# A change to a kernel

A Trainium2 kernel in raw Bass. Each change is traced through the code before it is run; then its result is given, and at the end why.

## The inputs

From the reference program:

~~~python
D_MODEL = 2048
BATCH = 1
SEQ = 256
DEPTH = 1
CHUNK = 64
HG_HEADS = 8
HG_DK = 128
HG_DV = 128
HG_WIDTH = HG_HEADS * HG_DV
AT_HEADS = 16
AT_DH = 64
AT_WIDTH = AT_HEADS * AT_DH
LEFT_CHUNKS = 8
BAND = (LEFT_CHUNKS + 1) * CHUNK
REL_CLIP = 256
N_REL = 2 * REL_CLIP + 1
D_FF = 4 * D_MODEL
N_BRANCH = 2
EPS = 1e-6
D_IN = 4 * HG_WIDTH + 3 * AT_WIDTH + N_BRANCH * D_MODEL
SPLIT_POINTS = (HG_WIDTH, 2 * HG_WIDTH, 3 * HG_WIDTH, 4 * HG_WIDTH,
                4 * HG_WIDTH + AT_WIDTH, 4 * HG_WIDTH + 2 * AT_WIDTH, 4 * HG_WIDTH + 3 * AT_WIDTH)
GRID_W = 64
GM_GROUPS = 8
GM_HEAD = 128
GM_WIDTH = GM_GROUPS * GM_HEAD
CHUNK_2 = 128
NA_HEADS = 16
NA_HEAD_DIM = 64
NA_WIDTH = NA_HEADS * NA_HEAD_DIM
NA_KR = 8
NA_KC = 16
IN_COLS = 2 * GM_WIDTH + 3 * NA_WIDTH + N_BRANCH * D_MODEL
D_FF_2 = 5504
CONV_W = 3
RMS_EPS = 1e-6
LN_EPS = 1e-5
NEG_INF = -1e30
_drawn_inputs = setup_inputs
def setup_inputs(seed=0):
    out = dict(first_inputs(seed))
    for name, value in second_inputs(seed + 1).items():
        if name != "x":
            out[name + "_2"] = value
    return out
def setup_inputs(seed=0):
    import zlib
    import numpy as np
    out = dict(_drawn_inputs(seed))
    spreads = {}
    factors = {'hg_norm_w': 6.794,
     'rel_bias': 5.947,
     'norm_mix_w': 4.459,
     'gm_ln_b_2': 8.0,
     'conv_b_2': 8.0,
     'norm_mlp_w': 8.0}
    for name, (base, spread) in spreads.items():
        noise = np.random.default_rng([zlib.crc32(name.encode()), seed]).standard_normal(out[name].shape)
        drawn = base * np.exp(spread * noise) if base else spread * noise
        out[name] = __import__('jax').numpy.asarray(drawn.astype(out[name].dtype))
    for name, factor in factors.items():
        out[name] = (out[name] * factor).astype(out[name].dtype)
    return out
~~~

## The kernel

This version passes the check below. Parts that the changes do not touch are left out, as marked.

~~~python
from contextlib import ExitStack
import concourse.bass as bass
import numpy as np
from concourse import mybir
F32 = mybir.dt.float32
F32R = mybir.dt.float32r
BF16 = mybir.dt.bfloat16
ALU = mybir.AluOpType
ACT = mybir.ActivationFunctionType
AX_X = mybir.AxisListType.X
ds = bass.ds
P = 128
T = 256
NT = T // P
D = 2048
KD = D // P
# ... lines 17 to 24 left out
MASKED = -3.0e38
RMS_EPS = 1e-6
LN_EPS = 1e-5
NREL_COLS = 384
# ... lines 29 to 34 left out
class Phase:
    def __init__(self, name, before, iters, blocks, tiles, crosses, shapes=None):
# ... lines 37 to 50 left out
    def cross(self, i, c):
        return self.cbase + self.crosses * i + c
# ... lines 53 to 97 left out
    out, before = {}, None
    for name, iters, blocks, tiles, crosses, shapes in plan:
        before = out[name] = Phase(name, before, iters, blocks, tiles, crosses, shapes)
# ... lines 101 to 111 left out
):
    ph = phases()
    last_phase = ph["ffn2last"]
    with ExitStack() as ctx:
# ... lines 116 to 127 left out
        G = sb("G", [P, 2 * KD, T])
# ... lines 129 to 138 left out
        work = sb("work", [P, 9, T + 2])
        cross = sb("cross", [P, 2, T])
        rs = sb("rs", [P, T])
# ... lines 142 to 146 left out
        AT = sb("AT", [P, 3, P])
# ... lines 148 to 152 left out
        bias = sb("bias", [P, 2, NREL_COLS])
# ... lines 154 to 158 left out
        eps_rms, eps_ln, hgw = small[:, 0:1], small[:, 1:2], small[:, 2:3]
        lbc, omlb, fm2 = small[:, 8:16], small[:, 16:24], small[:, 24:40]
        lbt = small[:, 40:64]
        def wk(n):
            return work[:, n, 0:T]
# ... lines 164 to 181 left out
        hi_done, lo_ready, w_used = sem("hi_done"), sem("lo_ready"), sem("w_used")
        acc_free, cross_ready = sem("acc_free"), sem("cross_ready")
# ... lines 184 to 191 left out
        def S(name):
            if name not in names:
                names[name] = sem(name)
            return names[name]
# ... lines 196 to 198 left out
        def _(sp):
# ... lines 200 to 210 left out
            def side(name, i, b):
                if name == "heads1" and b == 6:
                    offset = i * (2 * N_REL) + 1
                    sp.wait_ge(S("scores_read1"), i * 2)
                    sp.dma_start(bias[:, :, :], bass.AP(tensor=rel_bias.tensor, offset=offset,
                                                        ap=[[1, P], [N_REL, 2], [1, NREL_COLS]])).then_inc(S("bias1_in"), 16)
# ... lines 217 to 244 left out
        def _(pe):
# ... lines 246 to 267 left out
            def bank_free(p, i, t):
                pe.wait_ge(acc_free, p.tile(i, t) - 1 + TILE_CREDIT)
            def rms_sum(source=0, dst=psS):
                nc.tensor.matmul(dst[:, 0:T], ones[:, :], sqacc[:, source, :], start=True, stop=True).then_inc(stat_done, 1)
# ... lines 272 to 284 left out
            def transpose_pair(src, wait_name, full_name, read=None):
                def job(i):
                    if read is not None:
                        pe.wait_ge(S(read), i + 1)
                    pe.wait_ge(S(wait_name), i + 1)
                    for a in range(NT):
                        done = nc.tensor.transpose(psT[:, a * P:(a + 1) * P], src[:, a * P:(a + 1) * P], ident[:, :])
                    done.then_inc(S(full_name), 1)
                return job
            def decays(k):
                a, h = divmod(k, 2)
                def job(i):
                    if k == 0:
                        pe.wait_ge(S("lg_lo_ready"), i + 1)
                    else:
                        pe.wait_ge(S("decay_exp"), i * 4 + k)
                    rhs = sums[:, 4 * h + a:4 * h + a + 4, :]
                    nc.tensor.matmul(psE[:, :], lg_hi[:, a, :], rhs, start=True, stop=False)
                    nc.tensor.matmul(psE[:, :], lg_lo[:, a, :], rhs, start=False, stop=True).then_inc(S("decay_full"), 1)
                return job
            def pair_products(k):
                a, h = divmod(k, 2)
                def job(i):
                    pe.wait_ge(S("qE_ready"), i * 4 + k + 1)
                    pe.wait_ge(S("kE_ready"), i * 4 + k + 1)
                    if k:
                        pe.wait_ge(S("psA_read"), i * 4 + k)
                    for l in range(4):
                        if (k, l) in ((0, 0), (3, 3)):
                            lhsT, rhs = wk(1)[:, a * P:(a + 1) * P], wk(2)[:, a * P:(a + 1) * P]
                        else:
                            lhsT, rhs = HS[:, 2, l, :], HS[:, 1, l, :]
                        done = nc.tensor.matmul(psA[:, l * P:(l + 1) * P], lhsT, rhs, start=True, stop=True)
                    done.then_inc(S("pairs_full"), 1)
                return job
            def tile_pairs(i):
                pe.wait_ge(S("psA_read"), i * 4 + 4)
                nc.tensor.matmul(psA[:, 0:P], kTop[:, :], HS[:, 1, 3, :], start=True, stop=True).then_inc(S("top_full"), 1)
            def scan_out(i):
                pe.wait_ge(S("AT_ready"), i + 1)
                pe.wait_ge(S("top_copied"), i + 1)
                pe.wait_ge(S("v_ready"), i + 1)
# ... lines 327 to 329 left out
            def scan_rms(i):
# ... lines 331 to 345 left out
            def prob_transposes(h, x):
                parts = [(0, 0), (0, 1), (1, 1)] if x == 1 else [(0, 0), (0, 1), (1, 0), (1, 1)]
                def job(i):
                    pe.wait_ge(S(f"probs_ready{x}"), i * 2 + 2)
                    pe.wait_ge(S(f"av_ready{x}") if h == 0 else S(f"pT_ready{x}"), i + 1 if h == 0 else i * 2 + 1)
                    for n, (k, q) in enumerate(parts):
                        done = nc.tensor.transpose(psT[:, n * P:(n + 1) * P], probs[:, q, h, k * P:(k + 1) * P], ident[:, :])
                    done.then_inc(S(f"pT_full{x}"), 1)
                return job
            def attend(h, x):
                def job(i):
                    pe.wait_ge(S(f"pT_ready{x}"), i * 2 + h + 1)
                    dst = psS[64 * h:64 * h + 64, :]
                    nc.tensor.matmul(dst[:, 0:T], av_nat[:, 0, 64 * h:64 * h + 64], pT[:, 0:2, :],
                                     start=True, stop=False, skip_group_check=True)
                    if x == 1:
                        done = nc.tensor.matmul(dst[:, P:T], av_nat[:, 1, 64 * h:64 * h + 64], pT[:, 2, :],
                                                start=False, stop=True, skip_group_check=True)
                    else:
                        done = nc.tensor.matmul(dst[:, 0:T], av_nat[:, 1, 64 * h:64 * h + 64], pT[:, 2:4, :],
                                                start=False, stop=True, skip_group_check=True)
# ... lines 367 to 385 stand in the diff
                    pe.wait_ge(sq_added, KD)
# ... lines 387 to 392 left out
            def branches(name):
# ... lines 394 to 396 left out
                for i in range(p.iters):
                    for b in range(p.blocks):
                        pe.wait_ge(acc_free, p.tile(i, b) - 3 + TILE_CREDIT)
                        if b < 2:
                            pe.wait_ge(acc_free, p.tbase - 1 + b + TILE_CREDIT)
# ... lines 402 to 416 left out
            def ffn_bank_free(p, i, t):
                back = 1 if p.name.endswith("first") and t < 4 else 3
                pe.wait_ge(acc_free, p.tile(i, t) - back + TILE_CREDIT)
            def ffn(name, i, X, A, ready, finish=None, operand=None, sums=0):
                p, tile, waited = ph[name], 0, set()
                for b, s in enumerate(FFN[name]):
# ... lines 423 to 433 left out
                    if s.group not in waited:
                        pe.wait_ge(ready, made(name, i, s.group) + nk)
                        waited.add(s.group)
# ... lines 437 to 459 left out
            for t in range(HEADS):
                pe.wait_ge(S("gv_ready"), t + 1)
                done = nc.tensor.matmul(psT[:, 0:T], ones[:, :], G[:, 24 + t, :], start=t == 0, stop=t == HEADS - 1)
# ... lines 463 to 467 left out
            def mix(i):
                pe.wait_ge(S("vn_ready"), i + 1)
                for n in range(NT):
                    done = nc.tensor.matmul(psA[:, n * P:(n + 1) * P], v_nat[:, n, :],
                                            HS[:, 0:2, :, :].rearrange("p a b c -> p (a b c)")[:, ds(i * P, P)],
                                            start=True, stop=True)
                done.then_inc(S("mix_full"), 1)
            after2 = {
# ... lines 476 to 480 left out
                13: [prob_transposes(0, 2)],
                14: [attend(0, 2), prob_transposes(1, 2)],
                15: [attend(1, 2)],
# ... lines 484 to 503 left out
            pe.wait_ge(S("sqf_added"), KD)
# ... lines 505 to 510 stand in the diff
            act.dma_start(cols[:, :], columns).then_inc(v_in, 16)
            act.dma_start(Gf[:, 4736:4736 + 9 * P], range_sums).then_inc(S("sums_in"), 16)
            act.dma_start(ident[:, :], identity).then_inc(c_in, 16)
            act.dma_start(hgw, hg_norm).then_inc(S("hgw_in"), 16)
            act.dma_start(Gf[:, 5888:5888 + 9 * P], pair_masks).then_inc(S("masks_in"), 16)
            act.dma_start(convc[:, :, :].rearrange("p t j -> p (t j)"), conv_columns).then_inc(S("conv_in"), 16)
            def round_block(p, i, b):
# ... lines 518 to 522 left out
                if p.block(i, c) >= RAW + SLOTS:
                    act.wait_ge(w_used, p.block(i, b) + 1)
# ... lines 525 to 531 stand in the diff
            p = ph["heads1"]
            act.wait_ge(S("eps_set"), 4)
            act.wait_ge(v_in, 16)
            for j in range(KD):
# ... lines 536 to 538 left out
                    act.wait_ge(sq_added, j - 5)
                act.activation(wk(3 + j % 6), hT[:, j, :], ACT.Square).then_inc(sq_ready, 1)
# ... lines 541 to 546 stand in the diff
                act.wait_ge(S("lb_max"), 1)
                act.activation(lbt[:, 0:16], lbt[:, 0:16], ACT.Exp).then_inc(S("lb_exp"), 1)
            def round_sums():
                act.wait_ge(S("sums_in"), 16)
                link(act.activation(sums[:, :, :].rearrange("p a b -> p (a b)"), Gf[:, 4736:4736 + 9 * P], ACT.Copy))
            def round_masks():
                act.wait_ge(S("masks_in"), 16)
                link(act.activation(masks[:, :, :].rearrange("p a b -> p (a b)"), Gf[:, 5888:5888 + 9 * P], ACT.Copy))
            def sigmoid_of(n, wait_name, done_name, i):
                act.wait_ge(S(wait_name), i + 1)
                act.activation(wk(4), wk(n), ACT.Sigmoid).then_inc(S(done_name), 1)
            def softmax_exp(a, nk, x, i):
                act.wait_ge(S(f"max_ready{x}"), i * 2 + a + 1)
                for h in range(2):
                    ins = act.activation(probs[:, a, h, 0:nk], probs[:, a, h, 0:nk], ACT.Exp,
                                         bias=soft[:, 1, a, h:h + 1], accum_out=soft[:, 2, a, h:h + 1])
                    ins.then_inc(S(f"exp_done{x}"), 1)
            def evac_pT(h, x, i):
                n = 3 if x == 1 else 4
                act.wait_ge(S(f"pT_full{x}"), i * 2 + h + 1)
                if h == 1:
                    act.wait_ge(S(f"attended{x}"), i * 2 + 1)
                act.activation(pT[:, 0:n, :], psT[:, 0:n * P], ACT.Copy).then_inc(S(f"pT_ready{x}"), 1)
            def high_of_attention(x, i, X):
                act.wait_ge(S(f"attended{x}"), i * 2 + 2)
                act.activation(X[:, ds(i + HEADS, 1), 0:T], psS[:, 0:T].rearrange("p (a t) -> p a t", a=1),
                               ACT.Copy).then_inc(S(f"ybh_ready{x}"), 1)
            for i in range(p.iters):
                for b in range(p.blocks):
# ... lines 576 to 581 left out
                        first_stat()
                    if i == 0 and b == 5:
# ... lines 584 to 603 stand in the diff
                            act.wait_ge(S("kE_ready"), i * 4 + k)
                        act.activation(HS[:, 0, :, :], psE[:, :], ACT.Exp).then_inc(S("decay_exp"), 1)
# ... lines 606 to 631 stand in the diff
            def free_cross(p, i, t):
# ... lines 633 to 638 stand in the diff
                        round_block(p, i, b)
                        gate = G[:, ds(gate_of(i, b), 1), :]
                        act.activation(gate, gate, ACT.Sigmoid).then_inc(S(f"gates_ready{x}"), 1)
                        free_cross(p, i, b)
                        copy_cross(p, i, b, b, four_banks[b % 4])
                        for j in mixed_before(b, p.blocks):
                            act.wait_ge(S(f"mz_ready{x}"), i * 8 + j + 1)
                            act.activation(X[:, ds(i * 8 + j, 1), 0:T], work[:, 2 * (j % 2):2 * (j % 2) + 1, 0:T], ACT.Copy)\
                               .then_inc(S(f"mh_ready{x}"), 1)
            def operand_tile(n, X, j, wcol, p, i, t):
                act.wait_ge(acc_free, p.tile(i, t) + 1 + TILE_CREDIT)
                act.wait_ge(sq_added, n)
                act.activation(sqb[:, 0:1, :], hT[:, ds(j, 1), :], ACT.Square).then_inc(sq_ready, 1)
                act.activation(X[:, ds(j, 1), 0:T], hT[:, ds(j, 1), :], ACT.Copy, scale=wcol).then_inc(uh_ready, 1)
            def out_projection(name, X, n0, c0):
                p = ph[name]
                for i in range(p.iters):
                    for b in range(p.blocks):
                        round_block(p, i, b)
                        if b % 2:
                            j = i * 8 + b // 2
# ... lines 660 to 665 stand in the diff
                operand_tile(2 * KD + j, XY, j, fm2[:, j:j + 1], p, 0, j)
                if j:
# ... lines 668 to 670 left out
            def ffn1(name, i):
                p, tile, c = ph[name], 0, 0
                for b, s in enumerate(FFN[name]):
                    round_block(p, i, b)
                    if s.kind == "up" and s.half:
# ... lines 676 to 679 left out
                        act.activation(XU[:, ring_half(s.group, s.t), 0:T], wk(1), ACT.Copy).then_inc(S("act1_hi"), 1)
# ... lines 681 to 683 left out
                    tile += s.half if s.kind == "up" else 1
            ffn1("ffn1first", 0)
# ... lines 686 to 691 stand in the diff
            act.activation(rs1[:, :], rs[:, :], ACT.Exp, scale=-0.5).then_inc(S("rs1_ready"), 1)
# ... lines 693 to 698 stand in the diff
                if b % 2:
                    t = b // 2
# ... lines 701 to 706 stand in the diff
            for i in range(p.iters):
                for b in range(p.blocks):
                    round_block(p, i, b)
# ... lines 710 to 718 stand in the diff
                    if b == 6:
                        act.wait_ge(S("ya_z2"), i + 1)
                        act.activation(XU[:, ds(i, 1), 0:T], work[:, 1:2, 0:T], ACT.Copy).then_inc(S("yah_ready2"), 1)
                    if b == 8:
                        act.wait_ge(S("avT_full2"), i + 1)
                        act.activation(av_nat[:, :, :], psT[:, 0:T], ACT.Copy).then_inc(S("av_ready2"), 1)
                    if b == 7:
                        softmax_exp(0, T, 2, i)
                    if b == 9:
                        softmax_exp(1, T, 2, i)
                    if b == 13:
                        evac_pT(0, 2, i)
                    if b == 14:
                        evac_pT(1, 2, i)
                    if b == 15:
# ... lines 734 to 739 stand in the diff
                act.wait_ge(acc_free, p.tile(0, j) + 1 + TILE_CREDIT)
                if j >= 2:
                    act.wait_ge(S("outT_full"), j - 1)
                act.activation(sqb[:, j % 2, :], hT[:, j, :], ACT.Copy,
# ... lines 744 to 747 left out
            def ffn2(name, i):
                p, tile, c = ph[name], 0, 0
                for b, s in enumerate(FFN[name]):
                    round_block(p, i, b)
                    if b and complete(FFN[name][b - 1]):
# ... lines 753 to 756 left out
                        act.activation(wk(2 + u.value), work[:, u.value, 0:T], ACT.Identity, scale=convc[:, 0, ds(ch, 1)],
                                       bias=convc[:, 3, ds(ch, 1)]).then_inc(S("conv_first"), 1)
                        if u.value == 0:
                            act.wait_ge(S("gate_conv"), n + 1)
                            act.activation(wk(4), wk(2), ACT.Silu).then_inc(S("gate_silu"), 1)
                        else:
                            act.wait_ge(S("act2_z"), n + 1)
                            act.activation(XY[:, ring_half(u.group, u.t), 0:T], wk(5), ACT.Copy).then_inc(S("act2_hi"), 1)
                    if complete(s):
                        free_cross(p, i, tile)
                        copy_cross(p, i, c, b, ffn_bank(name, tile))
                        c += 1
# ... lines 769 to 777 stand in the diff
            link(act.activation(small[:, 4:6], psT[:, 0:NT], ACT.Ln, bias=eps_rms, scale=1.0 / D))
            act.activation(small[:, 6:8], small[:, 4:6], ACT.Exp, scale=-0.5).then_inc(S("out_rstd"), 1)
            act.wait_ge(S("out_rstd"), 1)
            act.wait_ge(S("out_copied"), KD)
            for c in range(2):
                part = Gf[:, D + c * D // 2:D + (c + 1) * D // 2]
                act.activation(part, part, ACT.Copy, scale=small[:, 7:8]).then_inc(S("out_scaled1"), 1)
# ... lines 785 to 791 left out
        def _(pool):
            def add_square(n):
                pool.wait_ge(sq_ready, n + 1)
                nc.gpsimd.tensor_tensor(sqacc[:, 0, :], sqacc[:, 0, :], sqb[:, 0, :], ALU.add).then_inc(sq_added, 1)
# ... lines 796 to 803 left out
            for j in range(KD):
                pool.wait_ge(sq_ready, j + 1)
                nc.gpsimd.tensor_tensor(sqacc[:, 0, :], sqacc[:, 0, :], wk(3 + j % 6), ALU.add).then_inc(sq_added, 1)
                pool.wait_ge(sq_added, j + 1)
# ... lines 808 to 815 stand in the diff
                        else:
                            pool.wait_ge(S("pairs_full"), i * 4 + k)
# ... lines 818 to 832 left out
            for b in range(p.blocks):
                add_square(2 * KD + b)
                pool.wait_ge(sq2_ready, b + 1)
                nc.gpsimd.tensor_tensor(sqacc[:, 1, :], sqacc[:, 1, :], sqb[:, 1, :], ALU.add).then_inc(sq2_added, 1)
# ... lines 837 to 843 left out
            for b in range(p.blocks):
                pool.wait_ge(S("sqf_ready"), b + 1)
                nc.gpsimd.tensor_tensor(sqacc[:, 0, :], sqacc[:, 0, :], wk(6 + b % 2), ALU.add).then_inc(S("sqf_added"), 1)
                pool.wait_ge(S("sqf_added"), b + 1)
        @block.vector
        def _(dve):
            link = Link(dve, dve_step)
            V = nc.vector
            def mark(ins, s, value):
                ins.then_inc(s, 1)
                dve.wait_ge(s, value)
            def low_part(p, i, b):
# ... lines 856 to 860 left out
                V.tensor_tensor(w_lo[s][:, 0:n], w_raw[s][:, 0:n], w_hi[s][:, 0:n].bitcast(F32),
# ... lines 862 to 868 stand in the diff
                mark(V.tensor_tensor(dst, dst, rs[:, :], ALU.mult), s, value)
            for n, (dst, value) in enumerate(((eps_rms, RMS_EPS), (eps_ln, LN_EPS), (small[:, 3:4], 0.0), (small[:, 4:5], 0.0))):
                V.memset(dst, value).then_inc(S("eps_set"), 1)
            for n in range(TILE_CREDIT):
                V.memset(small[:, 5 + n:6 + n], 0.0).then_inc(acc_free, 1)
            dve.wait_ge(S("eps_set"), 4)
            dve.wait_ge(acc_free, TILE_CREDIT)
# ... lines 876 to 878 left out
            mark(V.tensor_tensor(lbt[:, 8:16], cols[:, C_LB + 8:C_LB + 16], lbt[:, 16:24], ALU.subtract), S("lb_max"), 1)
# ... lines 880 to 894 left out
            def lower_bounds():
                dve.wait_ge(S("lb_exp"), 1)
                link(V.tensor_tensor(lbt[:, 16:24], lbt[:, 0:8], lbt[:, 8:16], ALU.add))
                link(V.reciprocal(lbt[:, 16:24], lbt[:, 16:24]))
                link(V.tensor_tensor(lbc, lbt[:, 0:8], lbt[:, 16:24], ALU.mult))
                link(V.tensor_tensor(omlb, lbt[:, 8:16], lbt[:, 16:24], ALU.mult))
            def first_tile(t, bank, dst):
                dve.wait_ge(w_used, 2 * t + 2)
                mark(V.tensor_copy(dst, bank[:, 0:T]), acc_free, t + 1 + TILE_CREDIT)
            def gate_query(i):
                dve.wait_ge(S("hq_sig"), i + 1)
                mark(V.scalar_tensor_tensor(wk(2), wk(2), HG_SCALE, wk(4), ALU.mult, ALU.mult), S("q_ready"), i + 1)
            def forget_gate(i):
                dve.wait_ge(S("hf_sig"), i + 1)
                link(V.tensor_scalar(wk(0), wk(4), omlb[:, ds(i, 1)], lbc[:, ds(i, 1)], ALU.mult, ALU.add))
                mark(V.tensor_scalar(wk(1), wk(0), -1.0, 1.0, ALU.mult, ALU.add), S("g_ready"), i + 1)
            def softmax_front(a, nk, x, i):
                dve.wait_ge(S(f"scores_full{x}"), i * 2 + a + 1)
                for h, bank in enumerate((psS, psX)):
                    c1 = P * a + T - 1
                    rel = bias[:, h, c1:(c1 - nk if c1 >= nk else None):-1]
                    link(V.scalar_tensor_tensor(probs[:, a, h, 0:nk], bank[:, 0:nk], AT_SCALE, rel, ALU.mult, ALU.add))
                mark(V.reduce_max(soft[:, 0, a, :], probs[:, a, :, 0:nk], AX_X), S(f"scores_read{x}"), i * 2 + a + 1)
                mark(V.tensor_scalar(soft[:, 1, a, :], soft[:, 0, a, :], -1.0, None, ALU.mult), S(f"max_ready{x}"), i * 2 + a + 1)
            def softmax_back(a, nk, x, i):
                dve.wait_ge(S(f"exp_done{x}"), i * 4 + 2 * a + 2)
                link(V.reciprocal(soft[:, 3, a, :], soft[:, 2, a, :]))
                link(V.tensor_scalar(probs[:, a, 0, 0:nk], probs[:, a, 0, 0:nk], soft[:, 3, a, 0:1], None, ALU.mult))
                mark(V.tensor_scalar(probs[:, a, 1, 0:nk], probs[:, a, 1, 0:nk], soft[:, 3, a, 1:2], None, ALU.mult),
                     S(f"probs_ready{x}"), i * 2 + a + 1)
            def low_of_attention(x, i, X):
                dve.wait_ge(S(f"ybh_ready{x}"), i + 1)
                mark(V.tensor_tensor(X[:, ds(i + HEADS, 1), T:2 * T], psS[:, 0:T].rearrange("p (a t) -> p a t", a=1),
                                     X[:, ds(i + HEADS, 1), 0:T].bitcast(F32), ALU.subtract), S(f"yb_ready{x}"), i + 1)
            p = ph["heads1"]
            for i in range(p.iters):
                for b in range(p.blocks):
                    if p.block(i, b):
                        low_part(p, i, b)
                    t = b // 2
# ... lines 935 to 976 stand in the diff
                        q = wk(2)[:, (k // 2) * P:(k // 2 + 1) * P].rearrange("p (a t) -> p a t", a=1)
                        if k == 0:
# ... lines 979 to 988 stand in the diff
                        mark(V.tensor_tensor(HS[:, 3, :, :], psA[:, :].rearrange("p (l t) -> p l t", l=4),
                                             masks[:, m0:m0 + 4, :], ALU.mult), S("psA_read"), i * 4 + k + 1)
                        dst = AT[:, 2 * a, :] if h == 0 else wk(8)[:, 0:P]
                        link(V.tensor_reduce(dst, HS[:, 3, :, :].rearrange("p l t -> p t l"), AX_X, ALU.add))
                        if h:
                            ins = V.tensor_tensor(AT[:, 2 * a, :], AT[:, 2 * a, :], wk(8)[:, 0:P], ALU.add)
                            if a:
# ... lines 996 to 1001 stand in the diff
                        scaled_tile(p, i, 6, b, 6, bank, wk(5), S("avz_ready"), i + 1)
# ... lines 1003 to 1015 stand in the diff
                                              rs[:, :].rearrange("p (a t) -> p a t", a=1), ALU.mult)
                        if n == 3:
# ... lines 1018 to 1030 stand in the diff
                        low_of_attention(1, i, XY)
            def branches(name, X):
                p, x = ph[name], name[-1]
                for i in range(p.iters):
                    for b in range(p.blocks):
# ... lines 1036 to 1038 left out
                        z = work[:, at + half:at + half + 1, 0:T]
                        tile_sum(p, i, b, b, b, four_banks[b % 4], wk(at + half))
                        gate = G[:, ds(gate_of(i, b), 1), :]
                        dve.wait_ge(S(f"gates_ready{x}"), i * 16 + b + 1)
                        link(V.tensor_tensor(z, z, gate, ALU.mult))
                        if half:
                            mark(V.tensor_tensor(wk(at), wk(at), wk(at + 1), ALU.add), S(f"mz_ready{x}"), i * 8 + j + 1)
                        for j in mixed_before(b, p.blocks):
                            dve.wait_ge(S(f"mh_ready{x}"), i * 8 + j + 1)
                            mark(V.tensor_tensor(X[:, ds(i * 8 + j, 1), T:2 * T], work[:, 2 * (j % 2):2 * (j % 2) + 1, 0:T],
                                                 X[:, ds(i * 8 + j, 1), 0:T].bitcast(F32), ALU.subtract),
                                 S(f"m_ready{x}"), i * 8 + j + 1)
            def add_to_residual(p, i, b, t, bank, j):
                dve.wait_ge(w_used, p.block(i, b) + 1)
                h = hT[:, ds(j, 1), :]
                link(V.tensor_tensor(h, bank[:, 0:T].rearrange("p (a t) -> p a t", a=1), h, ALU.add))
                mark(V.tensor_tensor(h, bank[:, T:2 * T].rearrange("p (a t) -> p a t", a=1), h, ALU.add), acc_free,
                     p.tile(i, t) + 1 + TILE_CREDIT)
            def low_operand(n, X, j, wcol):
                dve.wait_ge(uh_ready, n + 1)
                mark(V.scalar_tensor_tensor(X[:, ds(j, 1), T:2 * T], hT[:, ds(j, 1), :], wcol,
                                            X[:, ds(j, 1), 0:T].bitcast(F32), ALU.mult, ALU.subtract), x_ready, n + 1)
            def out_projection(name, X, n0, c0):
                p = ph[name]
                for i in range(p.iters):
                    for b in range(p.blocks):
                        low_part(p, i, b)
                        if b % 2:
                            j = i * 8 + b // 2
                            add_to_residual(p, i, b, b // 2, acc[b // 2 % 2], j)
                            low_operand(n0 * KD + j, X, j, cols[:, ds(j + c0, 1)])
# ... lines 1070 to 1072 left out
            def ffn1(name, i):
                p, tile, c = ph[name], 0, 0
                for b, s in enumerate(FFN[name]):
                    low_part(p, i, b)
                    bank = ffn_bank(name, tile)
                    if s.kind == "up" and s.half:
                        tile_sum(p, i, c, b, tile, bank, wk(0))
                        link(V.tensor_tensor(wk(0), wk(0), rs[:, :], ALU.mult))
                        n, at = made(name, i, s.group) + s.t, ring_half(s.group, s.t)
                        mark(V.scalar_tensor_tensor(wk(1), wk(0), 0.0, wk(0), ALU.max, ALU.mult), S("act1_z"), n + 1)
                        dve.wait_ge(S("act1_hi"), n + 1)
                        mark(V.tensor_tensor(XU[:, at, T:2 * T], wk(1), XU[:, at, 0:T].bitcast(F32), ALU.subtract),
# ... lines 1085 to 1099 left out
            mark(V.tensor_tensor(wk(8), wk(8), rs1[:, :], ALU.mult), S("ms2_ready"), 1)
            dve.wait_ge(rs_ready, 3)
            link(V.tensor_tensor(rs[:, :], rs[:, :], rs1[:, :], ALU.mult))
# ... lines 1103 to 1119 left out
            for i in range(p.iters):
                for b in range(p.blocks):
# ... lines 1122 to 1153 left out
                    if b == 9:
                        tile_sum(p, i, 4, b, 4, bank, wk(8))
                        link(V.tensor_tensor(G[:, ds(i * 4, 1), :], work[:, 8:9, 0:T], rs[:, :].rearrange("p (a t) -> p a t", a=1), ALU.mult))
                        softmax_front(1, T, 2, i)
                    if b == 10:
                        softmax_back(1, T, 2, i)
                    if b in (11, 13, 15):
                        n = (b - 9) // 2
                        tile_sum(p, i, 4 + n, b, 4 + n, bank, wk(8))
                        ins = V.tensor_tensor(G[:, ds(i * 4 + n, 1), :], work[:, 8:9, 0:T],
                                              rs[:, :].rearrange("p (a t) -> p a t", a=1), ALU.mult)
                        if n == 3:
                            mark(ins, S("gates_z2"), i + 1)
# ... lines 1167 to 1173 left out
            for val in range(2):
                for edge in (0, T + 1):
                    link(V.memset(work[:, val, edge:edge + 1], 0.0))
            dve.wait_ge(rs_ready, 4)
            def ffn2(name, i):
                p, tile, c = ph[name], 0, 0
                for b, s in enumerate(FFN[name]):
                    low_part(p, i, b)
                    if b and complete(FFN[name][b - 1]):
                        u = FFN[name][b - 1]
                        z, y = work[:, u.value, 1:T + 1], wk(2 + u.value)
# ... lines 1185 to 1187 left out
                        link(V.scalar_tensor_tensor(y, z, convc[:, 1, ds(ch, 1)], y, ALU.mult, ALU.add))
                        ins = V.scalar_tensor_tensor(y, work[:, u.value, 2:T + 2], convc[:, 2, ds(ch, 1)], y, ALU.mult, ALU.add)
                        if u.value == 0:
                            mark(ins, S("gate_conv"), n + 1)
                        else:
                            link(ins)
                            dve.wait_ge(S("gate_silu"), n + 1)
                            mark(V.tensor_tensor(wk(5), wk(4), y, ALU.mult), S("act2_z"), n + 1)
                            dve.wait_ge(S("act2_hi"), n + 1)
                            mark(V.tensor_tensor(XY[:, at, T:2 * T], wk(5), XY[:, at, 0:T].bitcast(F32), ALU.subtract),
                                 S("act2_ready"), n + 1)
                    if complete(s):
                        z = work[:, s.value, 1:T + 1]
                        tile_sum(p, i, c, b, tile, ffn_bank(name, tile), z)
                        mark(V.tensor_tensor(z, z, rs[:, :], ALU.mult), S("conv_z"),
# ... lines 1203 to 1210 left out
            def copy_out(j):
                dve.wait_ge(S("outT_full"), j + 1)
                o = Gf[:, 0:NT * D].rearrange("p (a n) -> p a n", a=NT)[:, :, j * P:(j + 1) * P]
                mark(V.tensor_copy(o, (psE, psA)[j % 2][:, 0:T].rearrange("p (a n) -> p a n", a=NT)), S("out_copied"), j + 1)
# ... lines 1215 to 1225 left out
def weight_block(a, name, i, b):
    def part(w, row, ntiles, col, ncols=P):
        return w[row:row + ntiles * P, col:col + ncols].reshape(ntiles, P, ncols).transpose(1, 0, 2)
# ... lines 1229 to 1235 stand in the diff
        t = b // 2
        starts = [0, 3, 2, 4]
# ... lines 1238 to 1262 left out
def shape_constants():
# ... lines 1264 to 1279 left out
    window = np.where(inside, 0.0, MASKED).astype(np.float32)[:, ::-1]
# ... lines 1281 to 1307 left out
~~~

## The check

Each version is built for the chip and then run in the instruction-level simulator with its race detector on. The run must end, and the outputs must be finite and agree with the reference within bounds. A version can fail by a data race, a semaphore race, a deadlock, NaN or inf, wrong values, a read of memory that it has not written, or a refusal by the build. The simulator fills memory that was never written with NaN and refuses most reads of bytes that still belong to an earlier tile.

## Change 1, to the kernel above

~~~diff
--- before.py
+++ after.py
@@ -367,19 +367,20 @@
                     done.then_inc(S(f"attended{x}"), 1)
                 return job
             after1 = {
-                7: [transpose_pair(wk(0), "lg_ready", "lgT_full")],
-                8: [decays(0)],
+                5: [transpose_pair(wk(0), "lg_ready", "lgT_full")],
+                6: [decays(0)],
+                8: [pair_products(0), decays(1)],
                 9: [transpose_pair(wk(5), "vi_ready", "vT_full")],
-                10: [pair_products(0), decays(1)],
-                12: [pair_products(1), decays(2)],
+                10: [pair_products(1), decays(2)],
+                12: [pair_products(2), decays(3)],
                 13: [scores(0, P, 1)],
-                14: [pair_products(2), decays(3), transpose_pair(wk(5), "avz_ready", "avT_full", "v_ready")],
+                14: [pair_products(3), transpose_pair(wk(5), "avz_ready", "avT_full", "v_ready")],
                 15: [scores(1, T, 1)],
-                16: [pair_products(3)],
-                18: [tile_pairs],
-                19: [scan_out, prob_transposes(0, 1)],
-                20: [attend(0, 1), prob_transposes(1, 1)],
-                21: [scan_rms, attend(1, 1)],
+                17: [tile_pairs],
+                18: [scan_out],
+                19: [prob_transposes(0, 1)],
+                20: [scan_rms, attend(0, 1), prob_transposes(1, 1)],
+                21: [attend(1, 1)],
             }
             def first_sum(i):
                 if i == 0:
@@ -505,6 +506,7 @@
             for a in range(NT):
                 done = nc.tensor.matmul(psT[:, a:a + 1], sqacc[:, 0, a * P:(a + 1) * P], ones[:, 0:1], start=True, stop=True)
             done.then_inc(S("out_sum"), 1)
+        LOG_EXP = "natural_log_exp_and_others"
         @block.scalar
         def _(act):
             link = Link(act, act_step)
@@ -525,7 +527,7 @@
                 act.activation(w_hi[s][:, 0:n], w_raw[s][:, 0:n], ACT.Copy).then_inc(hi_done, 1)
             def copy_cross(p, i, c, b, bank):
                 act.wait_ge(w_used, p.block(i, b) + 1)
-                act.activation(cross[:, c % 2, :], bank[:, T:2 * T], ACT.Copy).then_inc(cross_ready, 1)
+                act.activation(cross[:, p.cross(i, c) % 2, :], bank[:, T:2 * T], ACT.Copy).then_inc(cross_ready, 1)
             def rstd(dst, src, width, eps, tmp, done):
                 link(act.activation(tmp, src, ACT.Ln, bias=eps, scale=1.0 / width))
                 act.activation(dst, tmp, ACT.Exp, scale=-0.5).then_inc(done, 1)
@@ -541,6 +543,7 @@
                 act.activation(XU[:, j, 0:T], hT[:, j, :], ACT.Copy, scale=cols[:, C_MIX1 + j:C_MIX1 + j + 1]).then_inc(uh_ready, 1)
                 if j == KD - 3:
                     round_block(p, 0, 0)
+            act.preload_act_table_set(LOG_EXP)
             def first_stat():
                 act.wait_ge(stat_done, 1)
                 rstd(rs[:, :], psS[:, 0:T], D, eps_rms, rs1[:, :], rs_ready)
@@ -584,20 +587,24 @@
                         round_sums()
                     if i == 0 and b == 6:
                         round_masks()
+                    if i and b == 0:
+                        act.preload_act_table(ACT.Sigmoid)
                     if b == (1 if i else 4):
+                        sigmoid_of(0, "hf_z", "hf_sig", i)
+                    if b == (3 if i else 4):
+                        act.wait_ge(S("g_ready"), i + 1)
                         sigmoid_of(2, "hq_z", "hq_sig", i)
-                    if b == (3 if i else 4):
-                        act.wait_ge(S("q_ready"), i + 1)
-                        sigmoid_of(0, "hf_z", "hf_sig", i)
+                        act.preload_act_table(ACT.Ln)
+                        act.activation(wk(0), wk(0), ACT.Ln).then_inc(S("lg_ready"), 1)
+                        act.preload_act_table(ACT.Sigmoid)
                     if b == 5:
-                        act.wait_ge(S("g_ready"), i + 1)
-                        sigmoid_of(3, "hg_z", "hg_sig", i)
-                        act.activation(wk(0), wk(0), ACT.Ln).then_inc(S("lg_ready"), 1)
-                    if b == 7:
                         act.wait_ge(S("lgT_full"), i + 1)
                         act.activation(lg_hi[:, :, :], psT[:, 0:T], ACT.Copy).then_inc(S("lg_hi_ready"), 1)
-                    if b in (8, 10, 12, 14):
-                        k = (b - 8) // 2
+                        act.wait_ge(S("q_ready"), i + 1)
+                        sigmoid_of(3, "hg_z", "hg_sig", i)
+                        act.preload_act_table_set(LOG_EXP)
+                    if b in (6, 8, 10, 12):
+                        k = (b - 6) // 2
                         act.wait_ge(S("decay_full"), i * 4 + k + 1)
                         if k:
                             act.wait_ge(S("qE_ready"), i * 4 + k)
@@ -606,26 +613,27 @@
                     if b == 9:
                         act.wait_ge(S("vT_full"), i + 1)
                         act.activation(v_nat[:, :, :], psT[:, 0:T], ACT.Copy).then_inc(S("v_ready"), 1)
+                    if b == 13:
+                        softmax_exp(0, P, 1, i)
                     if b == 14:
                         act.wait_ge(S("avT_full"), i + 1)
                         act.activation(av_nat[:, :, :], psT[:, 0:T], ACT.Copy).then_inc(S("av_ready1"), 1)
-                    if b == 13:
-                        softmax_exp(0, P, 1, i)
                     if b == 15:
                         softmax_exp(1, T, 1, i)
-                    if b == 18:
+                    if b == 17:
                         act.wait_ge(S("top_full"), i + 1)
                         act.activation(AT[:, 1, :], psA[:, 0:P], ACT.Copy).then_inc(S("top_copied"), 1)
-                    if b == 19:
+                    if b == 18:
                         act.wait_ge(S("o_full"), i + 1)
                         act.activation(wk(0), psE[:, 0:T], ACT.Copy).then_inc(S("o_copied"), 1)
+                    if b == 19:
                         evac_pT(0, 1, i)
                     if b == 20:
-                        evac_pT(1, 1, i)
-                    if b == 21:
                         act.wait_ge(S("o_sum"), i + 1)
                         link(act.activation(wk(5), psE[:, 0:T], ACT.Ln, bias=eps_rms, scale=1.0 / P))
                         act.activation(wk(5), wk(5), ACT.Exp, scale=-0.5).then_inc(S("o_rstd"), 1)
+                        evac_pT(1, 1, i)
+                    if b == 21:
                         act.wait_ge(S("ya_z1"), i + 1)
                         act.activation(XY[:, ds(i, 1), 0:T], work[:, 0:1, 0:T], ACT.Copy).then_inc(S("yah_ready1"), 1)
                         high_of_attention(1, i, XY)
@@ -633,6 +641,7 @@
                 act.wait_ge(acc_free, p.tile(i, t) - 1 + TILE_CREDIT)
             def branches(name, X):
                 p, x = ph[name], name[-1]
+                act.preload_act_table(ACT.Sigmoid)
                 act.wait_ge(S(f"gates_z{x}"), HEADS)
                 for i in range(p.iters):
                     for b in range(p.blocks):
@@ -660,6 +669,7 @@
                             operand_tile(n0 * KD + j, X, j, cols[:, ds(j + c0, 1)], p, i, b // 2)
             branches("branch1", XU)
             out_projection("out1", XY, 1, C_MLP1)
+            act.preload_act_table_set(LOG_EXP)
             act.wait_ge(stat_done, 2)
             rstd(rs[:, :], psS[:, 0:T], D, eps_rms, rs1[:, :], rs_ready)
             def next_operand(p, j):
@@ -686,6 +696,7 @@
             for i in range(ph["ffn1"].iters):
                 ffn1("ffn1", i)
             ffn1("ffn1last", 0)
+            act.preload_act_table_set(LOG_EXP)
             next_operand(ph["ffn1last"], KD - 1)
             act.wait_ge(stat_done, 3)
             link(act.activation(rs[:, :], psS[:, 0:T], ACT.Ln, bias=eps_rms, scale=1.0 / D))
@@ -693,6 +704,7 @@
             act.wait_ge(S("ms2_ready"), 1)
             link(act.activation(rs[:, :], wk(8), ACT.Ln, bias=eps_rms, scale=1.0 / D))
             act.activation(rs[:, :], rs[:, :], ACT.Exp, scale=-0.5).then_inc(rs_ready, 1)
+            act.preload_act_table(ACT.Gelu_apprx_tanh)
             p = ph["gmv"]
             for b in range(p.blocks):
                 round_block(p, 0, b)
@@ -701,6 +713,7 @@
                     copy_cross(p, 0, t, b, acc[t % 2])
                     act.wait_ge(S("gv_z"), t + 1)
                     act.activation(G[:, 24 + t, :], G[:, 24 + t, :], ACT.Gelu_apprx_tanh).then_inc(S("gv_ready"), 1)
+            act.preload_act_table_set(LOG_EXP)
             act.wait_ge(S("gv_sq_used"), HEADS)
             rstd(rs1[:, :], psE[:, 0:T], WIDTH, eps_ln, wk(4), S("gv_rstd"))
             p = ph["heads2"]
@@ -710,9 +723,12 @@
                     t = b // 2
                     if b % 2:
                         copy_cross(p, i, t, b, acc[t % 2])
+                    if b == 0:
+                        act.preload_act_table(ACT.Gelu_apprx_tanh)
                     if b == 1:
                         act.wait_ge(S("u_z"), i + 1)
                         act.activation(wk(0), wk(0), ACT.Gelu_apprx_tanh).then_inc(S("u_ready"), 1)
+                        act.preload_act_table_set(LOG_EXP)
                     if b == 4:
                         act.wait_ge(S("vh_full"), i + 1)
                         act.activation(v_nat[:, :, :], psT[:, 0:T], ACT.Copy).then_inc(S("vn_ready"), 1)
@@ -734,6 +750,7 @@
                         high_of_attention(2, i, XU)
             branches("branch2", XY)
             out_projection("out2", XU, 3, C_FFN2)
+            act.preload_act_table_set(LOG_EXP)
             act.wait_ge(stat_done, 5)
             rstd(rs[:, :], psS[:, 0:T], D, eps_rms, rs1[:, :], rs_ready)
             def final_tile(p, j):
@@ -769,9 +786,11 @@
                     if name == "ffn2last" and b:
                         final_tile(p, b - 1)
                     tile += s.half if s.kind == "up" else (2 if s.group < 0 else 1)
+            act.preload_act_table(ACT.Silu)
             ffn2("ffn2first", 0)
             for i in range(ph["ffn2"].iters):
                 ffn2("ffn2", i)
+            act.preload_act_table_set(LOG_EXP)
             ffn2("ffn2last", 0)
             final_tile(ph["ffn2last"], KD - 1)
             act.wait_ge(S("out_sum"), 1)
@@ -808,8 +827,8 @@
             p = ph["heads1"]
             for i in range(p.iters):
                 for b in range(p.blocks):
-                    if b in (8, 10, 12, 14):
-                        k = (b - 8) // 2
+                    if b in (6, 8, 10, 12):
+                        k = (b - 6) // 2
                         pool.wait_ge(S("decay_exp"), i * 4 + k + 1)
                         if k == 0:
                             pool.wait_ge(S("g_ready"), i + 1)
@@ -862,7 +881,7 @@
                                 ALU.subtract).then_inc(lo_ready, 1)
             def tile_sum(p, i, c, b, t, bank, dst):
                 dve.wait_ge(cross_ready, p.cross(i, c) + 1 - RAW // 2)
-                mark(V.tensor_tensor(dst, bank[:, 0:T], cross[:, c % 2, :], ALU.add), acc_free,
+                mark(V.tensor_tensor(dst, bank[:, 0:T], cross[:, p.cross(i, c) % 2, :], ALU.add), acc_free,
                      p.tile(i, t) + 1 + TILE_CREDIT)
             def scaled_tile(p, i, c, b, t, bank, dst, s, value):
                 tile_sum(p, i, c, b, t, bank, dst)
@@ -935,42 +954,32 @@
                     bank = acc_first if t == 0 else acc[(t - 1) % 2]
                     if i == 0:
                         if b == 1:
-                            first_tile(0, bank, wk(2))
+                            first_tile(0, bank, wk(0))
                         if b == 3:
-                            first_tile(1, bank, wk(0))
+                            first_tile(1, bank, wk(2))
                         if b == 4:
                             dve.wait_ge(rs_ready, 1)
+                            mark(V.tensor_tensor(wk(0), wk(0), rs[:, :], ALU.mult), S("hf_z"), 1)
+                            lower_bounds()
+                            forget_gate(i)
                             mark(V.tensor_tensor(wk(2), wk(2), rs[:, :], ALU.mult), S("hq_z"), 1)
-                            lower_bounds()
                             gate_query(i)
-                            mark(V.tensor_tensor(wk(0), wk(0), rs[:, :], ALU.mult), S("hf_z"), 1)
-                            forget_gate(i)
                     else:
                         if b == 1:
-                            scaled_tile(p, i, 0, b, 0, bank, wk(2), S("hq_z"), i + 1)
+                            scaled_tile(p, i, 0, b, 0, bank, wk(0), S("hf_z"), i + 1)
                         if b == 2:
+                            forget_gate(i)
+                        if b == 3:
+                            scaled_tile(p, i, 1, b, 1, bank, wk(2), S("hq_z"), i + 1)
+                        if b == 4:
                             gate_query(i)
-                        if b == 3:
-                            scaled_tile(p, i, 1, b, 1, bank, wk(0), S("hf_z"), i + 1)
-                        if b == 4:
-                            forget_gate(i)
                     if b == 5:
                         scaled_tile(p, i, 2, b, 2, bank, wk(3), S("hg_z"), i + 1)
-                    if b == 6:
-                        dve.wait_ge(S("hg_sig"), i + 1)
-                        if i == 0:
-                            dve.wait_ge(S("hgw_in"), 16)
-                        link(V.scalar_tensor_tensor(wk(3), wk(3), hgw, wk(4), ALU.mult, ALU.mult))
-                    if b == 7:
                         dve.wait_ge(S("lg_hi_ready"), i + 1)
                         mark(V.tensor_tensor(lg_lo[:, :, :], psT[:, 0:T].rearrange("p (a k) -> p a k", a=NT),
                                              lg_hi[:, :, :].bitcast(F32), ALU.subtract), S("lg_lo_ready"), i + 1)
-                        scaled_tile(p, i, 3, b, 3, bank, wk(5), S("vi_ready"), i + 1)
-                    if b == 8:
-                        dve.wait_ge(S("bias1_in"), 16 * i + 16)
-                        link(V.memset(bias[0:64, :, P:P + 64], MASKED))
-                    if b in (8, 10, 12, 14):
-                        k = (b - 8) // 2
+                    if b in (6, 8, 10, 12):
+                        k = (b - 6) // 2
                         dve.wait_ge(S("decay_exp"), i * 4 + k + 1)
                         if k:
                             dve.wait_ge(S("pairs_full"), i * 4 + k)
@@ -979,10 +988,15 @@
                             link(V.tensor_tensor(kTop[:, :], HS[:, 0, 0, :], wk(1)[:, 0:P], ALU.mult))
                         mark(V.tensor_tensor(HS[:, 1, :, :], HS[:, 0, :, :], q.to_broadcast([P, 4, P]), ALU.mult),
                              S("qE_ready"), i * 4 + k + 1)
-                    if b == 9:
-                        scaled_tile(p, i, 4, b, 4, bank, wk(7), S("k_z"), i + 1)
-                    if b in (10, 12, 14, 16):
-                        k = (b - 10) // 2
+                    if b == 6:
+                        dve.wait_ge(S("hg_sig"), i + 1)
+                        if i == 0:
+                            dve.wait_ge(S("hgw_in"), 16)
+                        link(V.scalar_tensor_tensor(wk(3), wk(3), hgw, wk(4), ALU.mult, ALU.mult))
+                    if b == 7:
+                        scaled_tile(p, i, 3, b, 3, bank, wk(5), S("vi_ready"), i + 1)
+                    if b in (8, 10, 12, 14):
+                        k = (b - 8) // 2
                         a, h = divmod(k, 2)
                         dve.wait_ge(S("pairs_full"), i * 4 + k + 1)
                         m0 = 4 * h + a
@@ -996,6 +1010,10 @@
                                 mark(ins, S("AT_ready"), i + 1)
                             else:
                                 link(ins)
+                    if b == 9:
+                        scaled_tile(p, i, 4, b, 4, bank, wk(7), S("k_z"), i + 1)
+                        dve.wait_ge(S("bias1_in"), 16 * i + 16)
+                        link(V.memset(bias[0:64, :, P:P + 64], MASKED))
                     if b == 11:
                         scaled_tile(p, i, 5, b, 5, bank, wk(6), S("qk_ready1"), i + 1)
                     if b == 13:
@@ -1003,13 +1021,7 @@
                         softmax_front(0, P, 1, i)
                     if b == 14:
                         softmax_back(0, P, 1, i)
-                    if b == 15:
-                        tile_sum(p, i, 7, b, 7, bank, wk(8))
-                        link(V.tensor_tensor(G[:, ds(i * 4, 1), :], work[:, 8:9, 0:T], rs[:, :].rearrange("p (a t) -> p a t", a=1), ALU.mult))
-                        softmax_front(1, T, 1, i)
-                    if b == 16:
-                        softmax_back(1, T, 1, i)
-                    if b in (17, 19, 21):
+                    if b in (15, 17, 19, 21):
                         n = (b - 15) // 2
                         tile_sum(p, i, 7 + n, b, 7 + n, bank, wk(8))
                         ins = V.tensor_tensor(G[:, ds(i * 4 + n, 1), :], work[:, 8:9, 0:T],
@@ -1018,13 +1030,18 @@
                             mark(ins, S("gates_z1"), i + 1)
                         else:
                             link(ins)
-                    if b == 19:
+                    if b == 15:
+                        softmax_front(1, T, 1, i)
+                    if b == 16:
+                        softmax_back(1, T, 1, i)
+                    if b == 18:
                         dve.wait_ge(S("o_copied"), i + 1)
                         mark(V.tensor_tensor(wk(4), wk(0), wk(0), ALU.mult), S("o_sq"), i + 1)
-                    if b == 21:
+                    if b == 20:
                         dve.wait_ge(S("o_rstd"), i + 1)
                         link(V.tensor_tensor(wk(0), wk(0), wk(5), ALU.mult))
                         mark(V.tensor_tensor(wk(0), wk(0), wk(3), ALU.mult), S("ya_z1"), i + 1)
+                    if b == 21:
                         dve.wait_ge(S("yah_ready1"), i + 1)
                         mark(V.tensor_tensor(XY[:, ds(i, 1), T:2 * T], work[:, 0:1, 0:T],
                                              XY[:, ds(i, 1), 0:T].bitcast(F32), ALU.subtract), S("ya_ready1"), i + 1)
@@ -1229,7 +1246,7 @@
     half = b % 2
     if name == "heads1":
         t = b // 2
-        starts = [0, 1, 3, 2, 5, 4, 6]
+        starts = [1, 0, 3, 2, 5, 4, 6]
         col = starts[t] * WIDTH + i * P if t < 7 else (7 * WIDTH + (t - 7) // 2 * D + (t - 7) % 2 * P + i * (2 * P))
         return part(a["w_in"][0], half * BLOCK, KB, col)
     if name == "heads2":
~~~

### Trace

Step 1. Hunks in order.
- PE `after1`: lg transposes move 7→5, decays and pair products two blocks earlier, `tile_pairs` to 17, `scan_out` 18, `scan_rms` 20. This touches psT, psE, psA.
- `LOG_EXP` and the `preload_act_table*` calls: activation tables only.
- `copy_cross` and `tile_sum`: `cross` slot becomes `p.cross(i, c) % 2`.
- ACT heads1: hf sigmoid first, then hq, Ln, lg_hi copy, hg. Exps move to blocks 6–12, `top_copied` to 17, `o_copied` to 18, `o_rstd` to 20.
- Pool: kE at blocks 6–12.
- DVE heads1: tile 0 is f in `wk(0)`, tile 1 is q in `wk(2)`. lg_lo moves to 5, qE to 6–12, psA reads to 8–14, bias memset to 9, `o_sq` to 18, `ya_z1` to 20.
- `weight_block`: `starts` begins `[1, 0`.

Step 2. Weight order. The old tile 0 used start 0 and went to `wk(2)` as q; the old tile 1 used start 1 and went to `wk(0)` as f. Now tile 0 uses start 1 and lands in `wk(0)` (`first_tile(0, bank, wk(0))` or `scaled_tile(p, i, 0, ..., wk(0), S("hf_z")`), and tile 1 uses start 0 and lands in `wk(2)`. The two halves agree for i = 0 and i > 0.

Step 3. Could the sigmoid scratch `wk(4)` be overwritten early? ACT writes hf_sig; DVE `forget_gate` reads `wk(4)` into `wk(0)` and marks `g_ready` on `wk(1)`. ACT does `act.wait_ge(S("g_ready"), i + 1)` before the hq sigmoid. `gate_query` reads it and marks `q_ready`; ACT waits on `q_ready` in block 5 before the hg sigmoid. DVE reads hg in block 6 after `hg_sig`. The next writer is DVE's `o_sq` at block 18. Each reuse has its wait.

Step 4. Block 4 at i = 0, for a cycle. DVE: rs_ready, hf_z=1, `lower_bounds` (needs `lb_exp`), `forget_gate` (needs hf_sig), hq_z=1, `gate_query`. ACT: sigmoid hf (needs hf_z), g_ready, sigmoid hq (needs hq_z), Ln. The `lb_exp` lines stand directly after the rstd in `first_stat`, whose call precedes the sigmoids in the loop body. The chain runs straight through. For i = 1: hf_z and hf_sig come at 1, g_ready at 2, hq_z and Ln at 3, q_ready at 4.

Step 5. `wk(0)` becomes log f in place. The DVE read for `wk(1)` finished before `g_ready`. PE block 5 waits `lg_ready`, and transposes to psT. The next write of `wk(0)` is ACT's `o_copied` at 18, after ACT waited `lgT_full`. At i+1, DVE overwrites `wk(0)` at block 1 after waiting `yah_ready1`, so the ACT copy into XY is over.

Step 6. Block 5 cycle? ACT waits lgT_full, copies lg_hi, waits q_ready (block 3 or 4), then hg_z. DVE does tile 2, marks hg_z, then waits lg_hi_ready. PE job 5 needs lg_ready, which ACT issued earlier. Tile 2 needs ACT's cross copy in block 5; those lines are left out, but the old code also had hg_z awaited in ACT block 5, which needs that copy to come first. No cycle appears.

Step 7. psT. The vi transposes at job 9 overwrite what lg_hi and lg_lo read. They wait `vi_ready`, marked by DVE in block 7, after lg_lo was marked in block 5. At the next iteration's job 5, the previous psT reader is `evac_pT(1)`, whose `pT_ready1` PE awaited in `attend(1, 1)`. The bank is never shared by two engines unordered.

Step 8. Are sums and masks ready for the earlier use? `round_sums` is linked in ACT block 5 before the lg_hi copy, and decays(0) waits lg_lo_ready, which follows lg_hi_ready. `round_masks` is linked in ACT block 6 before the `decay_exp` code; DVE reads masks in block 8 after pairs_full, which rests on qE and hence `decay_exp`. Both arrive in time.

Step 9. Decay pipeline at i = 0.
- k=0: PE job 6 makes decay_full 1; ACT block 6 makes decay_exp 1; DVE and Pool in block 6 make qE 1 and kE 1; PE job 8 makes pairs_full 1, then decays(1) after decay_exp 1.
- k=1: ACT block 8 waits decay_full 2, qE 1, kE 1. DVE block 8 waits decay_exp 2 and pairs_full 1, writes HS[1], then marks psA_read 1. Job 10 waits qE 2, kE 2, psA_read 1.
- k=3: exp at 12, `pair_products(3)` at job 14 with psA_read 3, and psA_read 4 in DVE block 14. `tile_pairs` at 17 waits `i * 4 + 4`.
Pool's branch has `else: pool.wait_ge(S("pairs_full"), i * 4 + k)`, which guards HS[2]. At i = 1 decays(0) overwrites psE, last read by the linked Ln of block 20, earlier on ACT than lg_hi_ready.

Step 10. Tail. Job 17 gives top_full, ACT block 17 copies AT[1], and job 18's `scan_out` waits AT_ready, top_copied, v_ready. ACT block 18 copies o to `wk(0)`; DVE block 18 squares it; `scan_rms` runs at job 20. ACT block 20 waits o_sum, writes `wk(5)`, then `evac_pT(1)` waits pT_full1=2 and attended1=1, both from the later jobs of PE block 20. `attend(0, 1)` needs pT_ready1=1 from ACT block 19. DVE block 20 waits o_rstd, and ACT block 21 waits ya_z1. `wk(5)` held avz, whose transpose ACT saw by `avT_full` at 14. The bodies of `scan_out` and `scan_rms` are partly left out. No wait points backwards.

Step 11. Bias memset at 9: it follows the `bias1_in` wait and is linked; the first reader is `softmax_front` at 13. Gates at 15 write `wk(8)` after the reduce at 14 on the same linked engine.

Step 12. Is cross parity safe? Heads1 has tiles 0..10, eleven crosses, so the old c=10 and next c=0 shared slot 0; the global index alternates them. Writer and reader both changed. Slot reuse needs cross n−2 read: `bank_free` waits `p.tile(i, t) - 1 + TILE_CREDIT`, so tiles to t−2 are done before PE's w_used that ACT awaits; `free_cross` waits the same in branches and ffn. Crosses are a subsequence of tiles, so n−2 is covered across phase ends too.

Step 13. Table preloads write no tensor. The Trainium skill's ScalarE page warns that a function absent from the active set gives wrong results silently, and says the compiler back end puts a load before every activation needing one. The printed preloads also fit: Sigmoid before hf at i > 0, Ln before Ln, Sigmoid before hg, the log/exp set before decay and softmax exps. At i = 0 no explicit Sigmoid load precedes hf, so that one rests on the automatic load. The method names themselves cannot be checked in the printed lines.

Step 14. Weighing. No fault was found. The riskiest new access is lg_hi/lg_lo reading psT in block 5 before vi reuses it, closed by `vi_ready` being marked in block 7 after `lg_lo_ready`. What remains is doubt over the preload calls and the left-out lines. The forecast is a pass.

Verdict before the run: it passes the check (chance of passing: 83 in 100).

### Result

The version passed the check. It also gave the right result on a Trainium2 chip.

## Why change 1 passed

A near version failed with a data race:

~~~text
RaceCondition: Single-core race (core 0)
WRITE(cross) without proper synchronization with prior op READ(cross) which is DVE instruction #127, but this WRITE is only synchronized with DVE instructions through #125.
Prior Instruction I-26414 : DVE TensorTensor wait:S[cross_ready]>=9 out=[dt.float32@work_set+2064:[[2322, 128], [1, 256]]] in=[dt.float32@acc1_set:[[512, 128], [1, 256]], dt.float32@cross_set:[[512, 128], [1, 256]]] op=AluOpType.add  update:S[acc_free]++1
[cut]
~~~

From that version to this one:

~~~diff
--- before.py
+++ after.py
@@ -528,5 +528,5 @@
             def copy_cross(p, i, c, b, bank):
                 act.wait_ge(w_used, p.block(i, b) + 1)
-                act.activation(cross[:, c % 2, :], bank[:, T:2 * T], ACT.Copy).then_inc(cross_ready, 1)
+                act.activation(cross[:, p.cross(i, c) % 2, :], bank[:, T:2 * T], ACT.Copy).then_inc(cross_ready, 1)
             def rstd(dst, src, width, eps, tmp, done):
                 link(act.activation(tmp, src, ACT.Ln, bias=eps, scale=1.0 / width))
@@ -882,5 +882,5 @@
             def tile_sum(p, i, c, b, t, bank, dst):
                 dve.wait_ge(cross_ready, p.cross(i, c) + 1 - RAW // 2)
-                mark(V.tensor_tensor(dst, bank[:, 0:T], cross[:, c % 2, :], ALU.add), acc_free,
+                mark(V.tensor_tensor(dst, bank[:, 0:T], cross[:, p.cross(i, c) % 2, :], ALU.add), acc_free,
                      p.tile(i, t) + 1 + TILE_CREDIT)
             def scaled_tile(p, i, c, b, t, bank, dst, s, value):
~~~

The riskiest place is the two-slot `cross` buffer where one heads1 iteration meets the next. Heads1 uses `c` 0 to 10, so with `c % 2` the last cross and the next iteration's first both take slot 0.

Before the change, `ya_z1` was marked in DVE block 21 after that block's `tile_sum`, and ACT's `act.wait_ge(S("ya_z1"), i + 1)` in block 21 covered the read. Change 1 marks `ya_z1` in block 20, before the last `tile_sum`, and that cover is gone. What remains is `pe.wait_ge(acc_free, p.tile(i, t) - 1 + TILE_CREDIT)`, which proves reads only up to two tiles back.

The near version's message fits. Its read is of `cross` at offset 0, from `acc1`, into `work` at 2064 = 8 × 258, which is `wk(8)`: likely the n = 3 gate tile, c = 10 of i = 0. The write is ordered only through #125, while the read is #127; the write is likely c = 0 of i = 1.

`cross[:, p.cross(i, c) % 2, :]`, in both `copy_cross` and `tile_sum`, alternates slots across the boundary. A slot's previous reader is then always two crosses back, which that wait covers in heads1; in `branches` and `ffn2`, `free_cross` waits for the same count on ACT. The rule comes from the code; the message confirms the missing order.

The trace in hindsight. The forecast was right. Step 12 decided it: it found that "the old c=10 and next c=0 shared slot 0" and closed reuse with the two-back `acc_free` wait. One detail is false: step 6 puts `q_ready` in block 3 or 4, but the new `gate_query` marks it in DVE block 4 for every i, as step 4 says; the conclusion of step 6 does not rest on it. Step 12's count of eleven is the number of cross indices per iteration: at i = 0 `first_tile` takes tiles 0 and 1 without a cross, which agrees with `cross_ready>=9` for c = 10 in the message. The slot parity goes by the index, so it is unaffected.

One gap: steps 1 and 10 followed the move of `ya_z1` to block 20 without noting that its wait in block 21 had been what protected the old slot choice.

Step 12's eleven cross indices per iteration and its `bank_free` calls, and step 10's `scan_out` and `scan_rms`, rest partly on left-out lines. Step 6 inferred the order of the cross copy from the old code.

The result settles step 13's doubt about the preload names and the missing explicit Sigmoid load at i = 0: the build accepted them, and the chip's result was right.

To carry over. When a reschedule moves a semaphore mark ahead of a buffer read, check whether a wait on that mark had been protecting the buffer's reuse. For a two-slot ring indexed within an iteration, test an odd count at the iteration boundary.
